# A change to a kernel

A Trainium2 kernel in raw Bass. Each change is traced through the code before it is run; then its result is given, and at the end why.

## The inputs

From the reference program:

~~~python
D_MODEL = 1024
BATCH = 1
SEQ = 256
DEPTH = 2
DN_HEAD_DIM = 128
DN_HEADS = D_MODEL // (2 * DN_HEAD_DIM)
DN_WIDTH = DN_HEADS * DN_HEAD_DIM
DN_CONV = 5
DN_CHUNK = 64
HG_EXPAND = 128
HG_HEAD_DIM = 128
HG_HEADS = D_MODEL // (2 * HG_HEAD_DIM)
HG_KEY_WIDTH = HG_HEADS * HG_EXPAND
HG_VAL_WIDTH = HG_HEADS * HG_HEAD_DIM
HG_CHUNK = 32
D_FF = 2816
FFN_CONV = 3
EPS = 1e-6
IN_SIZES = (3 * DN_WIDTH, DN_WIDTH, 2 * DN_HEADS, 2 * DN_HEADS,
            HG_KEY_WIDTH, HG_KEY_WIDTH, HG_KEY_WIDTH, HG_VAL_WIDTH, HG_VAL_WIDTH,
            D_MODEL, D_MODEL)
IN_COLS = 4 * DN_WIDTH + 4 * DN_HEADS + 3 * HG_KEY_WIDTH + 2 * HG_VAL_WIDTH + 2 * D_MODEL
HEAD_DIM = 64
N_HEADS = D_MODEL // HEAD_DIM
A_KV_HEADS = 4
CMP_BLOCK = 32
CMP_STRIDE = 16
CMP_HIDDEN = 256
SEL_BLOCK = 64
N_SELECT = 16
WINDOW_A = 512
QUERY_BLOCK = 128
B_KV_HEADS = 2
WINDOW_B = 128
N_A_LAYERS = max(1, DEPTH // 2)
CONV_WIDTH = 3
ROPE_THETA = 10000.0
NEG = -1e30
FORCE = 1e6
def setup_inputs(seed=0):
    out = dict(first_inputs(seed))
    for name, value in second_inputs(seed + 1).items():
        if name != "x":
            out[name + "_2"] = value
    return out
def setup_inputs(seed=0):
    import zlib
    import numpy as np
    out = dict(_drawn_inputs(seed))
    spreads = {}
    factors = {'dn_norm': 4.406,
     'hg_norm': 4.816,
     'ffn_conv_bias': 3.147,
     'norm_attn_2': 6.011,
     'norm_ffn_2': 2.77,
     'kv_norm_2': 8.0,
     'b_sinks_2': 9.368,
     'ffn_conv_b_2': 2.82,
     'final_norm_2': 8.061}
    for name, (base, spread) in spreads.items():
        noise = np.random.default_rng([zlib.crc32(name.encode()), seed]).standard_normal(out[name].shape)
        drawn = base * np.exp(spread * noise) if base else spread * noise
        out[name] = jnp.asarray(drawn.astype(out[name].dtype))
    for name, factor in factors.items():
        out[name] = (out[name] * factor).astype(out[name].dtype)
    return out
~~~

## The kernel

This version passes the check below. Parts that the changes do not touch are left out, as marked.

~~~python
import numpy as np
from contextlib import ExitStack
import concourse.bass as bass
from concourse import mybir
F = mybir.dt.float32
R = mybir.dt.float32r
U8 = mybir.dt.uint8
ALU = mybir.AluOpType
ACT = mybir.ActivationFunctionType
AX = mybir.AxisListType.X
NEG = -1e30
EPS = 1e-6
# ... lines 13 to 15 left out
def par_layout():
    at, n = {}, 0
    for name, w in [("mix_norm", 16), ("ffn_norm", 16), ("final_norm", 8), ("norm_attn_2", 16),
# ... lines 19 to 22 left out
        at[name] = n
# ... lines 24 to 37 left out
    def up(self, *key, of=None):
        self.n += self.by
        if key:
            self.value[key] = self.n
        if of is not None:
            of.append((self.h, self.n))
        return self.h, self.by
# ... lines 45 to 47 left out
        key = key if isinstance(key, tuple) else (key,)
# ... lines 49 to 60 left out
    def give(self, *key):
        self.free.append((self.bank[key], key))
# ... lines 63 to 68 left out
class Waits:
    def __init__(self, e):
        self.e, self.seen = e, {}
    def wait_ge(self, h, v):
        if v > self.seen.get(id(h), 0):
            self.seen[id(h)] = v
            self.e.wait_ge(h, v)
# ... lines 76 to 80 left out
def program(nc, a):
    P_AT, P_W = par_layout()
    ctx = ExitStack()
    with ctx:
        def sb(name, w, dt=F):
            return ctx.enter_context(nc.sbuf_tensor(name, [128, w], dt))
        def line(name, by=1):
            lines.append(Line(ctx.enter_context(nc.semaphore(name)), by))
            return lines[-1]
# ... lines 90 to 92 left out
        XH, XL = sb("XH", 2048, R), sb("XL", 2048, R)
        X = sb("X", 2048)
# ... lines 95 to 99 left out
        SM = sb("SM", 512)
        ONES = sb("ONES", 128)
        with nc.sbuf_tensor("SB", [128, 13312], F) as SB:
            pass
        sb("SB_low", 8704)
        XH2, XL2 = sb("XH2", 2048, R), sb("XL2", 2048, R)
        sb("SB_high", 512)
        with nc.sbuf_tensor("SA", [128, 11280], F) as SA:
# ... lines 108 to 114 stand in the diff
        s_mv = line("s_mv_loaded", 16)
        s_w2, s_cd, s_out = line("s_w2_loaded", 16), line("s_cd_loaded", 16), line("s_out_stored", 16)
        def par(name, i=0, n=1):
            return PR[:, P_AT[name] + i:P_AT[name] + i + n]
        def cn(name, w=128):
            return C[:, CN[name]:CN[name] + w]
        def fence(*key):
            return P[key], A[key], V[key]
# ... lines 123 to 126 left out
        WFN, rsT = SM[:, 236:244], SM[:, 244:246]
# ... lines 128 to 131 left out
        NORM = {"m0": ("mix_norm", 0), "m1": ("mix_norm", 8), "f0": ("ffn_norm", 0), "f1": ("ffn_norm", 8),
# ... lines 133 to 150 left out
            for c in range(4):
                plan.append((a[f"w_out{l}"][c], 2048))
        def ffn_plan(up, down):
            for c in range(11):
                plan.append((up[c], 2048))
                plan.append((up[11 + c], 2048))
            for c in range(11):
                plan.append((down[c], 2048))
# ... lines 159 to 165 stand in the diff
            else:
                plan.append((a["a_w_gl"], 8 * 48) if c == 10 else (a["a_w_in"][c], 2048))
        for c in range(4):
            plan.append((a["a_w_out"][c], 2048))
        ffn_plan(a["f2_in0"], a["f2_out0"])
        plan.append((a["b_w_kv"][0], 2048))
        for c in range(4):
            plan.append((a["b_w_q"][c], 2048))
# ... lines 174 to 196 left out
        it, hq = SA[:, 3072:4096], SA[:, 4096:5120]
# ... lines 198 to 259 left out
        KZ, VP = SA[:, 2048:6144], SA[:, 6144:9216]
# ... lines 261 to 269 left out
        hid = SB[:, 10240:10496].rearrange("p (n k g c) -> p n k g c", n=2, k=2, g=4)
# ... lines 271 to 273 left out
        KC = SB[:, 1024:1152]
        KCv = KC.rearrange("p (g r n) -> p g r n", g=4, r=2)
# ... lines 276 to 284 left out
        r1, n1, n2 = (SB[:, 3072 + 256 * i:3328 + 256 * i] for i in range(3))
# ... lines 286 to 291 left out
        def kz(g, r, wd):
            return KZ[:, (g * 2 + r) * 512:(g * 2 + r) * 512 + 512].rearrange("p (x n) -> p x n", x=2)[:, :, 0:wd]
        def kzs(g, r):
            return KZ[:, (g * 2 + r) * 256:(g * 2 + r) * 256 + 256]
        def v_blocks(x, n):
            return VP[:, x * 1536:x * 1536 + n * 192].rearrange("p (b r d) -> p b r d", b=n, r=3)
        def vz(block, r):
            at = block * 192 + (64 if r == 0 else 0)
            return VP[:, at:at + 128]
        def tensor(e):
            w = Waits(e)
# ... lines 303 to 312 left out
            def chunk():
                i = next(use)
                w.wait_ge(*A["w hi", i])
                w.wait_ge(*V["w lo", i])
                return i, half(WH, i), half(WL, i)
# ... lines 318 to 320 left out
            def feat(key, nk=8, st=None, width=256, xh=XH, xl=XL, xo=0, ready=x_halves, opens=None):
                i, wh, wl = chunk()
                for g in range(0, width // 128, 2):
                    p = bank(*key, g // 2)
                    for k in range(nk):
                        if k == 6 and opens is not None:
                            square_sum(opens)
                        x = slice((xo + k) * 256, (xo + k) * 256 + 256)
                        ready(st, xo + k)
                        for j in range(2):
                            s = slice(k * width + (g + j) * 128, k * width + (g + j) * 128 + 128)
                            o = p[:, j * 256:j * 256 + 256]
                            mm(o, wh[:, s], xh[:, x], k == 0 and j == 0, False)
                            mm(o, wh[:, s], xl[:, x], False, False)
                            last = mm(o, wl[:, s], xh[:, x], False, k == nk - 1)
                    last.then_inc(*P.up("ps", *key, g // 2))
                P.note("w", i)
# ... lines 338 to 345 left out
            def tokm(key, st):
                i, wh, wl = chunk()
                p = bank(*key)
                for j in range(2):
                    pairs = []
                    for k in range(8):
                        s, x = slice(k * 256, k * 256 + 256), slice(k * 256 + j * 128, k * 256 + j * 128 + 128)
                        pairs.append((XH[:, x], XL[:, x], wh[:, s], wl[:, s]))
                    last = tri(p[:, j * 256:j * 256 + 256], pairs, st)
                last.then_inc(*P.up("ps", *key))
                P.note("w", i)
# ... lines 357 to 372 left out
            def square_sum(st):
                p = bank("sq", st)
                w.wait_ge(*V["ones"])
                w.wait_ge(*V["sq sum", st, 3])
                mm(p[:, 0:256], ones, SQ[0][:, 0:256], True, False)
                last = mm(p[:, 0:256], ones, SQ[0][:, 256:512], False, True)
                if st == "n":
                    w.wait_ge(*V["sq sum", "n2", 3])
                    mm(p[:, 256:512], ones, SQ2[0][:, 0:256], False, False)
                    last = mm(p[:, 256:512], ones, SQ2[0][:, 256:512], False, True)
                last.then_inc(*P.up("ps", "sq", st))
                ps.give("sq", st)
            def rs_turned(st):
                p = bank(st, "rsT")
                w.wait_ge(*A["rs", st])
                for j in range(2):
                    last = tr(p[:, j * 16:j * 16 + 16], rs[0:16, j * 128:j * 128 + 128], k=16)
                last.then_inc(*P.up("ps", st, "rsT"))
                ps.give(st, "rsT")
            def project(st, after, nxt, xh, xl, xo=0):
                P.note("sq", nxt)
                for c in range(4):
                    feat((st, "out", c), st=after, xh=xh, xl=xl, xo=xo)
                    ps.give(st, "out", c, 0)
                P.note("f0", nxt)
            def mixer(l):
# ... lines 399 to 404 left out
                for c in range(6):
                    feat((st, "qkv", c), st=st, opens=None if c else st)
# ... lines 407 to 413 left out
                for c in range(2):
                    feat((st, "hq", c), st=st)
                    ps.give(st, "hq", c, 0)
                    if c == 0:
                        turned((st, "abT"), 16, abT, V["ab", st])
                        rs_turned(st)
                feat((st, "f", 0), st=st)
                ps.give(st, "abT")
                feat((st, "f", 1), st=st)
# ... lines 423 to 442 left out
                for h in range(4):
# ... lines 444 to 468 left out
                    if h < 2:
                        feat((st, "f", h + 2), st=st)
                    else:
                        tokm((st, "it", h - 2), st)
# ... lines 473 to 524 left out
                def zproj(c):
                    feat((st, "zp", c), st=st)
                    ps.give(st, "zp", c, 0)
                def gate(c):
                    feat((st, "gate", c), st=st)
# ... lines 530 to 608 left out
                def y_halves(_, k):
                    w.wait_ge(*A["y hi", st, k // 2])
                    w.wait_ge(*V["y lo", st, k // 2])
                for c in range(2):
                    feat((st, "bdn", c), 4, width=512, xh=INH, xl=INL, ready=y_halves)
                    for n in range(2):
                        ps.give(st, "bdn", c, n)
                    feat((st, "bhg", c), 4, width=512, xh=INH, xl=INL, xo=4, ready=y_halves)
# ... lines 617 to 619 left out
            def down(st, nxt):
                banks = [bank(st, "down", n) for n in range(4)]
                P.note("sq", nxt)
# ... lines 623 to 642 left out
                P.note("f0", nxt)
            def ffn(st, nxt):
                for c in range(11):
                    feat((st, "a", c), st=st, opens=None if c else st)
                    feat((st, "u", c), st=st)
                    ps.give(st, "a", c, 0)
                    ps.give(st, "u", c, 0)
                P.note("f0", st + "down")
                down(st, nxt)
            def rope_tile(key, src, plain, rot, n=256):
# ... lines 653 to 655 left out
                mm(p[:, 256:256 + n], rot, src, True, True).then_inc(*P.up("ps", *key))
# ... lines 657 to 661 left out
            def nsa():
# ... lines 663 to 671 left out
                def hidden(n, hf):
# ... lines 673 to 675 left out
                    p = ps[st, "hid", n]
# ... lines 677 to 679 left out
                    last.then_inc(*P.up("ps", st, "hid", n, hf))
                    P.note("w", i)
                    if hf:
                        ps.give(st, "hid", n)
                def hidden_turn(n):
                    p = bank(st, "hidT", n)
                    w.wait_ge(*A["hid", st, n])
# ... lines 687 to 692 left out
                    w.wait_ge(*A["k raw", n])
                    for g in range(4):
                        rope_tile((st, "rope k", n, g), kr[:, (g // 2) * 256:(g // 2) * 256 + 256],
                                  (d0, d1)[g % 2], (dr0, dr1)[g % 2])
                def q_chunk(c):
                    feat((st, "q", c), st=st)
                    ps.give(st, "q", c, 0)
                feat((st, "kc"), st=st, opens=st)
# ... lines 701 to 716 stand in the diff
                rope_k(1)
                narrow((st, "gl"), 48, st)
                hidden(1, 1)
                q_chunk(0)
                turned((st, "glT"), 48, glT, V["gl", st])
                ps.give(st, "glT")
                hidden_turn(0)
                hidden_turn(1)
                q_chunk(1)
                p = bank(st, "kcc")
                w.wait_ge(*s_w2["w2"])
# ... lines 728 to 749 left out
                P.note("fs", st)
                def cmp_scores():
                    p = bank(st, "cs")
                    w.wait_ge(*V["KC"])
                    w.wait_ge(*V["rope q", st, 7])
                    for j in range(2):
                        for i in range(8):
                            c = (j * 8 + i) * 32
                            last = mm(p[:, c:c + 32], Q[:, i * 256 + j * 128:i * 256 + j * 128 + 128],
                                      KC[:, i // 2 * 32:i // 2 * 32 + 32], c == 0, True)
# ... lines 760 to 766 left out
                                      PC[:, j * 256 + hf * 128:j * 256 + hf * 128 + 128])
                    last.then_inc(*P.up("ps", st, "pct"))
                    ps.give(st, "pct")
                def scores(h):
                    t_, r, g = h // 2, h % 2, h // 4
                    w.wait_ge(*V["rope q", st, t_])
                    for j in range(2):
                        wd = 128 * (j + 1)
# ... lines 775 to 781 stand in the diff
                            .then_inc(*P.up("ps", st, "sc", h, j))
                def turn(h):
                    pb = PBu[h % 3]
                    w.wait_ge(*V["weighed", st, h])
                    for j in range(2):
                        p, at = bank(st, "tu", h, j), 256 * j
                        for c in range(2 * (j + 1)):
                            last = tr(p[:, c * 128:c * 128 + 128], pb[:, at + c * 128:at + c * 128 + 128])
                        last.then_inc(*P.up("ps", st, "tu", h, j))
                    for j in range(2):
                        ps.give(st, "tu", h, j)
                def av(h):
                    t_, r, g = h // 2, h % 2, h // 4
                    pt = PTu[h % 2]
# ... lines 796 to 802 stand in the diff
                        for x in range(2):
                            for k in range(j + 1):
                                c = 256 * j + (x * (j + 1) + k) * 128
                                last = mm(o, vz(x * 8 + k * 4 + g, r), pt[:, c:c + 128], (r, j, x) == (0, 0, 0), False)
                    if r:
                        w.wait_ge(*V["VCp"])
                        w.wait_ge(*A["PcT"])
                        last = mm(p[:, 0:256], VCp[:, t_ * 128:t_ * 128 + 128], PcT[:, t_ // 4 * 256:t_ // 4 * 256 + 256], False, True)
                    last.then_inc(*P.up("ps", st, "av", h))
                    if r:
                        ps.give(st, "av", t_)
# ... lines 814 to 822 stand in the diff
                            cmp_scores()
                        if h == 4:
                            cmp_turn()
                    if 0 <= h - 2 < 16:
                        turn(h - 2)
                    if h < 16:
                        for j in range(2):
                            ps.give(st, "sc", h, j)
# ... lines 831 to 835 left out
            def swa():
                st = "s"
                feat((st, "kv"), st="sk", xh=XH2, xl=XL2, opens=st)
                ps.give(st, "kv", 0)
                def heads_kv():
                    w.wait_ge(*A["kv"])
                    p = bank(st, "kvT")
                    for j in range(2):
                        last = tr(p[:, j * 128:j * 128 + 128], kv[:, 256 + j * 128:384 + j * 128])
                    last.then_inc(*P.up("ps", st, "kvT"))
# ... lines 846 to 848 left out
                    ps.give(st, "kvT")
                def q_chunk(c):
                    feat((st, "q", c), st=st)
                    ps.give(st, "q", c, 0)
                q_chunk(0)
                rs_turned(st)
                heads_kv()
                q_chunk(1)
                rope_q(st, 0)
                P.note("fs", st)
# ... lines 859 to 865 stand in the diff
                        mm(p[:, 0:128], Q[:, t_ * 256:t_ * 256 + 128], k[:, 0:128], True, False)
                        mm(p[:, 128:384], Q[:, t_ * 256 + 128:t_ * 256 + 256], k, False, False)
                        mm(p[:, 128:256], id16, mp16, False, False)
                        mm(p[:, 0:512].rearrange("p (a b) -> p a b", a=2)[:, :, 0:128], id16,
                           mb16.unsqueeze(1).to_broadcast([128, 2, 128]), False, True).then_inc(*P.up("ps", st, "sc", t_, r))
                def turn(t_):
                    pb = PBu[t_ % 3]
                    w.wait_ge(*V["weighed", st, t_])
                    for r in range(2):
                        p = bank(st, "tu", t_, r)
                        for c in range(3):
                            last = tr(p[:, c * 128:c * 128 + 128], pb[:, r * 384 + c * 128:r * 384 + c * 128 + 128])
                        last.then_inc(*P.up("ps", st, "tu", t_, r))
                    for r in range(2):
                        ps.give(st, "tu", t_, r)
# ... lines 881 to 887 stand in the diff
                        mm(p[:, 0:256], vz(g, r), pt[:, 0:256], r == 0, False)
                        last = mm(p[:, 128:256], vz(2 + g, r), pt[:, 256:384], False, r == 1)
                    last.then_inc(*P.up("ps", st, "av", t_))
                    ps.give(st, "av", t_)
                for t_ in range(8 + 3):
                    if t_ < 8:
                        scores(t_)
# ... lines 895 to 906 left out
            P.note("sq", "m0")
            P.note("f0", "m0")
# ... lines 909 to 916 left out
        def scalar(e):
            w = Waits(e)
# ... lines 919 to 925 left out
            def waits(*pairs):
                for s in pairs:
                    w.wait_ge(*s)
# ... lines 929 to 938 left out
            def chunk():
                at["use"] += 1
                split_to(at["use"] + NWS - 1)
            def square(st, n, added):
                waits(added, *fence("sq", st))
                act(SQ[n], X[:, 512 * n:512 * n + 512], ACT.Square, "sq", st, n)
            def rms(st):
                waits(P["ps", "sq", st], V["eps"], V["nw", st])
                act(rs, ps["sq", st][:, 0:256], ACT.Ln, "ln", st, bias=eps, scale=1.0 / 1024, of=ps.out("sq", st))
                w.wait_ge(*A["ln", st])
                act(rs, rs, ACT.Exp, "rs", st, scale=-0.5)
            def upper(st, n, added, free):
                waits(added, *free)
                for k in (2 * n, 2 * n + 1):
                    s = slice(k * 256, k * 256 + 256)
                    e.mul(halves_of(st)[0][:, s], X[:, s], norm_gain(st, k)).then_inc(*A.up("x hi", st, k))
            def project(st, nxt, free):
                A.note("sq", nxt)
# ... lines 957 to 961 left out
                A.note("f0", nxt)
            def mixer(l):
                st = f"m{l}"
                f0 = fence("f0", st)
                rms(st)
                tables("silu_and_others")
                def finish(c):
                    waits(V["conv", st, c], *f0)
# ... lines 970 to 973 left out
                for c in range(6):
# ... lines 975 to 977 left out
                    waits(V["scaled", st, c], *f0)
# ... lines 979 to 1012 left out
                def logs(c):
# ... lines 1014 to 1016 left out
                    waits(A["f exp", st, c], *(f0 if c < 2 else [V["k out", st, c - 2]]))
# ... lines 1018 to 1031 left out
                for h in range(4):
# ... lines 1033 to 1046 left out
                    if h >= 2:
                        c = h - 2
                        waits(P["ps", st, "it", c], V["rsT", st])
                        for j in range(2):
                            e.mul(v3(it, 2)[:, j, c * 256:c * 256 + 256], v3(ps[st, "it", c][:, :], 2)[:, j], rsT[:, j:j + 1]) \
# ... lines 1052 to 1056 left out
                f2 = fence("f2", st)
# ... lines 1058 to 1123 left out
                f3 = fence("f3", st)
# ... lines 1125 to 1195 left out
            def down(st, nxt):
                A.note("sq", nxt)
                for c in range(9):
                    chunk()
                up = P["f0", st + "down"]
                for n in range(4):
# ... lines 1202 to 1206 left out
                    if nxt == "n":
                        waits(*fence("sq", nxt))
                        for k in (0, 1):
                            s = slice((2 * n + k) * 256, (2 * n + k) * 256 + 256)
                            act(SQ2[n][:, k * 256:k * 256 + 256], X[:, s], ACT.Square, "sq2", n,
                                scale=par("final_norm", 2 * n + k))
# ... lines 1213 to 1217 left out
                A.note("f0", nxt)
            def ffn1(l):
                st = f"f{l}"
                f0 = fence("f0", st)
                rms(st)
                tables("silu_and_others")
                def upper_in(c):
                    waits(V["in", st, c], *f0)
                    cp(INH[:, c * 512:c * 512 + 512], F1[c % 3][:, 512:1024], "in hi", st, c)
                for c in range(11):
                    chunk()
                    b, x, t = F1[c % 3], FR[c % 2], FT[c % 2]
                    waits(V["scaled", st, c, 0], *f0)
# ... lines 1231 to 1247 left out
            def ffn2(l):
                st = f"g{l}"
                f0 = fence("f0", st)
                rms(st)
                tables("silu_and_others")
                def upper_in(c):
                    waits(V["in", st, c], *f0)
                    cp(INH[:, c * 512:c * 512 + 512], F2[c % 3][:, 1024:1536], "in hi", st, c)
                for c in range(11):
                    chunk()
                    b, x, t = F2[c % 3], FR[c % 2], FT[c % 2]
                    for part in range(2):
                        waits(V["scaled", st, c, part], *f0)
# ... lines 1261 to 1278 left out
            def nsa():
                st = "n"
                f0 = fence("f0", st)
                waits(P["ps", "sq", st], *f0)
                act(n1, ps["sq", st][:, 0:256], ACT.Ln, "ln1", bias=eps, scale=1.0 / 1024, of=ps.out("sq", st))
                w.wait_ge(*A["ln1"])
                act(n2, n1, ACT.Exp, "r1 sq", scale=-1.0)
                act(r1, n1, ACT.Exp, "r1", scale=-0.5)
                w.wait_ge(*V["sq2 r1"])
# ... lines 1288 to 1292 left out
                chunk()
                def hidden(n, hf):
                    chunk()
                    if hf:
                        w.wait_ge(*P["ps", st, "hid", n, 1])
                        act(HID[n], ps[st, "hid", n][0:60, 0:256], ACT.Gelu_apprx_tanh, "hid", st, n, of=ps.out(st, "hid", n))
                def k_raw(n):
                    chunk()
# ... lines 1301 to 1308 stand in the diff
                hidden(1, 1)
                tables("exp_and_others")
                for c in range(4):
                    chunk()
                    w.wait_ge(*P["ps", st, "q", c, 0])
                    cp(RAWQ[:, c * 512:c * 512 + 512], ps[st, "q", c, 0][:, :], "q raw", st, c, of=ps.out(st, "q", c, 0))
                    if c == 0:
                        w.wait_ge(*P["ps", st, "glT"])
                        act(gl, v3(ps[st, "glT"][:, 0:96], 2), ACT.Exp, "gl exp", scale=-1.0, of=ps.out(st, "glT"))
                A.note("fs", st)
                fs = fence("fs", st)
# ... lines 1320 to 1326 stand in the diff
                    s, pb = stn[h % 3], PBu[h % 3]
                    waits(*fs)
                    if h > 2:
                        w.wait_ge(*P["ps", st, "tu", h - 3, 1])
                    for i, (j, x, at, wd) in enumerate(parts):
                        w.wait_ge(*V["max", st, h, j])
                        e.activation(pb[:, at:at + wd], ps[st, "sc", h, j][:, x * wd:x * wd + wd], ACT.Exp, bias=s[:, i:i + 1],
# ... lines 1334 to 1337 left out
                    for j in range(2):
                        w.wait_ge(*P["ps", st, "tu", h, j])
                        cp(PTu[h % 2][:, 256 * j:256 + 512 * j], ps[st, "tu", h, j][:, 0:256 + 256 * j], "pt", st, h, of=ps.out(st, "tu", h, j))
                def av(h):
                    t_ = h // 2
                    if h % 2:
                        w.wait_ge(*P["ps", st, "av", h])
# ... lines 1345 to 1352 stand in the diff
                        w.wait_ge(*V["pc in"])
                        o = PC.rearrange("p (h n) -> p h n", n=16)[:, :, 0:15]
                        act(o, o, ACT.Exp, "pc exp")
                    if h == 4:
                        w.wait_ge(*P["ps", st, "pct"])
                        cp(PcT, ps[st, "pct"][:, :], "PcT", of=ps.out(st, "pct"))
                    if 0 <= h - 2 < 16:
# ... lines 1360 to 1363 left out
                project("no", "g0", fs)
            def swa():
                st = "s"
                f0 = fence("f0", st)
                rms(st)
                chunk()
                waits(P["ps", st, "kv", 0], *f0)
# ... lines 1371 to 1377 stand in the diff
                    chunk()
                    w.wait_ge(*P["ps", st, "q", c, 0])
                    cp(RAWQ[:, c * 512:c * 512 + 512], ps[st, "q", c, 0][:, :], "q raw", st, c, of=ps.out(st, "q", c, 0))
                q_raw(0)
                heads_kv()
                tables("exp_and_others")
                q_raw(1)
                A.note("fs", st)
                fs = fence("fs", st)
                def soft(t_):
                    s, pb = sts[t_ % 3], PBu[t_ % 3]
                    waits(*fs)
# ... lines 1390 to 1420 left out
                project("so", "g1", fs)
            w.wait_ge(*s_par["par"])
            tables("natural_log_exp_and_others")
            A.note("sq", "m0")
# ... lines 1425 to 1429 left out
            A.note("f0", "m0")
# ... lines 1431 to 1438 left out
        def vector(e):
            w = Waits(e)
# ... lines 1441 to 1452 left out
            def waits(*pairs):
                for s in pairs:
                    w.wait_ge(*s)
# ... lines 1456 to 1465 left out
            def chunk(n=1):
                for _ in range(n):
                    at["use"] += 1
                    split_to(at["use"] + NWS - 2)
            def lower(st, n):
                xh, xl = halves_of(st)
                for k in (2 * n, 2 * n + 1):
                    s = slice(k * 256, k * 256 + 256)
                    w.wait_ge(*A["x hi", st, k])
                    stt(xl[:, s], X[:, s], norm_gain(st, k), xh[:, s].bitcast(F), ALU.mult, ALU.subtract, "x lo", st, k)
            def squares(st, n, tiles=SQ, name=None, key="sq"):
# ... lines 1477 to 1479 left out
                w.wait_ge(*A[(key, st, n) if key == "sq" else (key, n)])
                if n > 1:
                    w.wait_ge(*V["sq sum", name, n - 1])
                tt(tiles[0], tiles[0], tiles[n], ALU.add, "sq sum", name, n)
            def added(st, n, bank, half_=False):
                s = slice(n * 512, n * 512 + 512)
                w.wait_ge(*P["ps", *bank])
                if half_:
                    stt(X[:, s], ps[bank][:, :], 0.5, X[:, s], ALU.mult, ALU.add, "x", st, n, of=ps.out(*bank))
                else:
                    tt(X[:, s], X[:, s], ps[bank][:, :], ALU.add, "x", st, n, of=ps.out(*bank))
            def project(st, nxt, half_=False):
                V.note("sq", nxt)
# ... lines 1493 to 1498 left out
                V.note("f0", nxt)
# ... lines 1500 to 1502 left out
            def turn_rs(st, by):
                w.wait_ge(*P["ps", st, "rsT"])
                ts(rsT, ps[st, "rsT"][:, 0:32].rearrange("p (j n) -> p j n", j=2)[:, :, 0], by, None, ALU.mult, None, "rsT", st,
                   of=ps.out(st, "rsT"))
# ... lines 1507 to 1535 left out
            def mixer(l):
                st = f"m{l}"
                f0 = fence("f0", st)
                waits(A["rs", st], *f0)
# ... lines 1540 to 1562 left out
                for c in range(2):
                    chunk()
                    scaled(hq[:, c * 512:c * 512 + 512], (st, "hq", c, 0), "hq", st, c)
                    if c == 0:
                        turn_rs(st, 128.0 ** -0.5)
# ... lines 1568 to 1571 left out
                def forget(c):
                    E_ = HT[c % 2][0]
                    waits(P["ps", st, "f", c, 0], *(f0 if c < 2 else [V["k out", st, c - 2]]))
# ... lines 1575 to 1599 left out
                waits(P["ps", st, "abT"], *f0)
# ... lines 1601 to 1619 left out
                waits(V["g", st], *f0, *(P["ps", st, "l2", n] for n in range(4)))
# ... lines 1621 to 1652 left out
                f2 = fence("f2", st)
# ... lines 1654 to 1754 left out
                f3 = fence("f3", st)
# ... lines 1756 to 1818 left out
            def down(st, nxt):
                V.note("sq", nxt)
# ... lines 1821 to 1835 left out
                V.note("f0", nxt)
# ... lines 1837 to 1845 left out
            def ffn1(l):
                st = f"f{l}"
                waits(A["rs", st], *fence("f0", st))
# ... lines 1849 to 1877 left out
            def ffn2(l):
                st = f"g{l}"
                waits(A["rs", st], *fence("f0", st))
# ... lines 1881 to 1912 left out
            def scale_x(st, wname, factors, out):
                for k in range(8):
                    s = slice(k * 256, k * 256 + 256)
                    stt(out[:, s], X[:, s], par(wname, k), factors, ALU.mult, ALU.mult, "x", st, k // 2)
            def rope_q(st, c):
                for i in (2 * c, 2 * c + 1):
# ... lines 1919 to 1923 left out
                    tt(tmp, ps[key][:, 256:512], SINq, ALU.mult, "q rot", st, i, of=ps.out(*key))
                    tt(Q[:, s], RAWQ[:, s], COSq, ALU.mult, "q rot", st, i)
                    w.wait_ge(*V["q rot", st, i])
                    tt(Q[:, s], Q[:, s], tmp, ALU.add, "rope q", st, i)
            def rope_k(bank, out, i, *key):
                p, tmp, a_ = ps[bank], TMP[:, (i % 2) * 256:(i % 2) * 256 + 256], KA[:, (i % 2) * 256:(i % 2) * 256 + 256]
                w.wait_ge(*P["ps", *bank])
                tt(tmp, p[:, 256:512], SINr, ALU.mult, "k rot", *key, of=ps.out(*bank))
                tt(a_, p[:, 0:256], COSr, ALU.mult, "k rot", *key, of=ps.out(*bank))
                w.wait_ge(*V["k rot", *key])
                for r in range(2):
                    h = slice(64 * r, 64 * r + 64)
                    tt(out[r][h], a_[h], tmp[h], ALU.add, *key)
            def angles(st):
                waits(A["rs", st], *fence("f0", st))
                tt(COSr, COS, rs, ALU.mult, "angles", st)
# ... lines 1940 to 1949 stand in the diff
                tt(n2, n2, ps["sq", st][:, 256:512], ALU.mult, "sq2 r1", of=ps.out("sq", st))
                waits(A["ln2"], A["ln1"])
                tt(n1, n1, n2, ALU.add, "ln sum")
# ... lines 1953 to 1966 stand in the diff
                        w.wait_ge(*P["ps", st, "cx", n, g])
                        pv = ps[st, "cx", n, g][:, 0:256].rearrange("p (i q) -> p q i", q=16)
                        tt(cxv[n][0:64, :, g * 15:g * 15 + 15], pv[0:64, :, 0:15], pe[0:64], ALU.add, of=ps.out(st, "cx", n, g))
                        tt(cxv[n][64:128, :, g * 15:g * 15 + 15], pv[64:128, :, 1:16], pe[64:128], ALU.add, "cx", st, n,
                           of=ps.out(st, "cx", n, g))
                def hidden_turn(n):
                    w.wait_ge(*P["ps", st, "hidT", n])
                    cp(hid[:, n, :, :, 0:15], ps[st, "hidT", n][:, 0:120].rearrange("p (k g c) -> p k g c", k=2, g=4), "hidT", n,
                       of=ps.out(st, "hidT", n))
                def keys(n):
                    for g in range(4):
                        if n or g:
                            w.wait_ge(*V["rope k", n if g else 0, g - 1 if g else 3])
                        rope_k((st, "rope k", n, g), [kz(g, r, 256)[:, n] for r in range(2)], g, "rope k", n, g)
# ... lines 1981 to 1990 stand in the diff
                w.wait_ge(*V["rope k", 1, 3])
                e.memset(PC, 0.0).then_inc(*V.up("PC 0"))
                chunk()
# ... lines 1994 to 2008 stand in the diff
                for kt in range(2):
                    for hf in range(2):
                        cp(hidE[:, (2 * kt + hf) * 128:(2 * kt + hf) * 128 + 128].rearrange("p (g r c) -> p g r c", g=2, r=4),
                           hid[:, 1, kt, 2 * hf:2 * hf + 2].unsqueeze(2).to_broadcast([128, 2, 4, 16]), "hidE")
                chunk()
                w.wait_ge(*P["ps", st, "kcc"])
                cp(kcr, ps[st, "kcc"][:, 0:64], "kcr", of=ps.out(st, "kcc"))
                w.wait_ge(*V["rope k", 1, 3])
                rope_q(st, 0)
                waits(P["ps", st, "vcc"], s_mv["mv"], A["r1"])
                for hf in range(2):
                    tt(VCp[:, hf * 512:hf * 512 + 512].rearrange("p (t c) -> p t c", t=4),
                       ps[st, "vcc"][:, hf * 128:hf * 128 + 128].unsqueeze(1).to_broadcast([128, 4, 128]),
                       MV.rearrange("p (t c) -> p t c", t=4), ALU.mult, "VCp", of=ps.out(st, "vcc"))
                chunk()
                cc = C[:, CN_CC:CN_CC + 15].unsqueeze(1).to_broadcast([128, 4, 15])
                cs = C[:, CN_CS:CN_CS + 15].unsqueeze(1).to_broadcast([128, 4, 15])
                w.wait_ge(*P["ps", st, "kcrot"])
# ... lines 2027 to 2033 stand in the diff
                rope_q(st, 1)
                chunk()
                rope_q(st, 2)
                V.note("fs", st)
                fs = fence("fs", st)
                def cmp_soft(part):
                    o4 = pcv[:, :, :, 0:15]
# ... lines 2041 to 2063 left out
                def tops(h):
# ... lines 2065 to 2067 left out
                    for j in range(2):
                        wd = 128 * (j + 1)
                        waits(P["ps", st, "sc", h, j], *fs)
# ... lines 2071 to 2078 left out
                    w.wait_ge(*V["inv g", st, h])
                    for i, (j, x, at_, wd) in enumerate(parts):
                        ts(pb[:, at_:at_ + wd], pb[:, at_:at_ + wd], s[:, 8 + i:9 + i], None, ALU.mult, None, "weighed", st, h)
                def av(h):
                    t_ = h // 2
                    if h % 2:
                        s = slice(t_ * 256, t_ * 256 + 256)
                        w.wait_ge(*A["o hi", st, t_])
# ... lines 2087 to 2093 stand in the diff
                    if h < 16:
                        tops(h)
                    if 2 <= h < 4:
                        cmp_soft(h - 2)
                    if 0 <= h - 1 < 16:
                        weigh(h - 1)
                    if h >= 3:
                        av(h - 3)
                project("no", "g0")
# ... lines 2103 to 2116 stand in the diff
                w.wait_ge(*V["rope ks", 1])
                rope_q(st, 0)
                V.note("fs", st)
                fs = fence("fs", st)
                def tops(t_):
                    s = sts[t_ % 3]
                    if t_ > 2:
                        w.wait_ge(*V["weighed", st, t_ - 3])
                    for r in range(2):
                        p = ps[st, "sc", t_, r]
                        waits(P["ps", st, "sc", t_, r], *fs)
# ... lines 2128 to 2168 left out
            tt(WFN, par("final_norm", 0, 8), par("norm_attn_2", 0, 8), ALU.mult, "wfn")
            V.note("sq", "m0")
# ... lines 2171 to 2176 left out
            V.note("f0", "m0")
# ... lines 2178 to 2186 left out
            scale_x("fin2", "final_norm_2", rs, dst)
        def sync(e):
            w = Waits(e)
# ... lines 2190 to 2201 left out
            for n in range(4):
                e.dma_start(X[:, 512 * n:512 * n + 512], a["xt"][:, 512 * n:512 * n + 512]).then_inc(*s_x[n].up("x"))
# ... lines 2204 to 2207 left out
            for i in range(2, len(plan)):
                if i in CD_LOADS:
                    st = CD_LOADS[i]
                    for s in fence("f0", st):
                        w.wait_ge(*s)
                    e.dma_start(CD, a["cd"]).then_inc(*s_cd.up(st))
                    if st == "n":
                        e.dma_start(W2, a["cmp_w2"]).then_inc(*s_w2.up("w2"))
                        e.dma_start(MV, a["mv"]).then_inc(*s_mv.up("mv"))
                load(i)
# ... lines 2218 to 2224 stand in the diff
        for s in lines:
            s.restart()
        block = ctx.enter_context(nc.Block())
        @block.sync
        def _(e):
            sync(e)
        @block.tensor
        def _(e):
            tensor(e)
        @block.scalar
        def _(e):
            scalar(e)
# ... lines 2237 to 2242 stand in the diff
    s, t = p[:, None], p[None, :]
    cn = np.zeros((128, CN_W), f)
    def put(name, m):
        cn[:, CN[name]:CN[name] + 128] = m
    put("ident", s == t)
    put("TU", s <= t)
    put("TL", s >= t)
    put("MF", np.where(s <= t, 0, NEG))
# ... lines 2251 to 2254 left out
    rot = (s == swap[None, :]).astype(f)
    put("ROT", rot)
# ... lines 2257 to 2269 left out
    mk = np.zeros((128, 3, 7, 128), f)
    for lv in range(7):
        b = 2 << lv
        same = s // b == t // b
# ... lines 2274 to 2284 left out
def layout(i):
# ... lines 2286 to 2292 left out
    a["par"] = np.ascontiguousarray(np.concatenate([
        fm(i["mix_norm"]), fm(i["ffn_norm"]), fm(i["final_norm"]), fm(i["norm_attn_2"]), fm(i["norm_ffn_2"]),
# ... lines 2295 to 2318 left out
    w1 = i["a_cmp_w1_2"][0].reshape(2, 2, 2, 8, 64, 256)
    a["cmp_w1"] = np.ascontiguousarray(w1.transpose(0, 2, 1, 4, 3, 5)).reshape(4, 128, 2048)
    w2 = i["a_cmp_w2_2"][0].reshape(2, 2, 128, 64)
    w2 = np.stack([w2, w2], axis=3)
    a["cmp_w2"] = np.ascontiguousarray(w2.transpose(2, 0, 1, 3, 4)).reshape(128, 512)
# ... lines 2324 to 2336 left out
~~~

## The check

Each version is built for the chip and then run in the instruction-level simulator with its race detector on. The run must end, and the outputs must be finite and agree with the reference within bounds. A version can fail by a data race, a semaphore race, a deadlock, NaN or inf, wrong values, a read of memory that it has not written, or a refusal by the build. The simulator fills memory that was never written with NaN and refuses most reads of bytes that still belong to an earlier tile. The race detector takes semaphore waits and drains, with what follows from them, as order. Queue order serves between TensorE's matmuls and transposes, except in the row-tile case below; on another engine it does not order a compute instruction's write after an earlier compute instruction's read, whatever the distance. It also counts as data races, when nothing orders them, two engines on one PSUM bank and 32-partition quadrant, reads included; two matmuls from different row tiles of one tiling mode into one bank and quadrant; and two Pool instructions in which different Q7 cores both read or both write the same 16 partitions, the cores being counted from each operand's start partition. A wait on an engine's compute instruction covers its earlier compute instructions. Most reads of SBUF or PSUM bytes last written under another tensor's name are refused, padding included.

## Change 1, to the kernel above

~~~diff
--- before.py
+++ after.py
@@ -108,7 +108,7 @@
             pass
         INH, INL = sb("INH", 22 * 256, R), sb("INL", 22 * 256, R)
         ps = Banks([ctx.enter_context(nc.psum_tensor(f"PS{i}", [128, 512], F)) for i in range(8)])
-        P, A, V = line("s_pe_group_done"), line("s_act_done"), line("s_dve_done")
+        P, A, V, G = (line(f"s_{name}_done") for name in ("pe_group", "act", "dve", "pool"))
         s_x = [line(f"s_x_loaded{i}", 16) for i in range(4)]
         s_par, s_cn, s_mk = line("s_par_loaded", 16), line("s_cn_loaded", 16), line("s_mk_loaded", 16)
         s_raw = [line(f"s_raw_loaded{i}", 16) for i in range(NRAW)]
@@ -159,7 +159,7 @@
         for l in range(2):
             mix_plan(l)
             ffn_plan(a[f"w_up{l}"], a[f"w_down{l}"])
-        for c in [4, 5, 6, "w0", 8, "w1", "w2", 10, "w3", 0, 1, 2, 3, 7, 9]:
+        for c in [4, 5, 6, 8, "w0", "w1", "w2", 10, "w3", 0, 1, 2, 3, 7, 9]:
             if c in ("w0", "w1", "w2", "w3"):
                 as_is.add(len(plan))
                 plan.append((a["cmp_w1"][int(c[1])], 2048))
@@ -701,16 +701,16 @@
                 ps.give(st, "kc", 0)
                 feat((st, "vc"), st=st)
                 ps.give(st, "vc", 0)
-                rs_turned(st)
                 for n in range(2):
                     bank(st, "hid", n)
                 feat((st, "k", 0), st=st)
                 ps.give(st, "k", 0, 0)
                 cmp_in(0, kc_raw, V["kc raw"])
+                feat((st, "k", 1), st=st)
+                ps.give(st, "k", 1, 0)
                 cmp_in(1, vc_raw, V["vc raw"])
                 hidden(0, 0)
-                feat((st, "k", 1), st=st)
-                ps.give(st, "k", 1, 0)
+                rs_turned(st)
                 rope_k(0)
                 hidden(0, 1)
                 hidden(1, 0)
@@ -775,7 +775,7 @@
                         p = bank(st, "sc", h, j)
                         w.wait_ge(*V["rope k", 0, g])
                         w.wait_ge(*V["rope k", 1, g])
-                        w.wait_ge(*V["KZ 0", st])
+                        w.wait_ge(*G["KZ 0", st])
                         o = v3(p[:, 0:2 * wd], 2)
                         mm(o, Q[:, t_ * 256 + j * 128:t_ * 256 + j * 128 + 128], kz(g, r, wd), True, False)
                         mm(o[:, :, wd - 128:wd], id16, mb16.unsqueeze(1).to_broadcast([128, 2, 128]), False, True) \
@@ -796,7 +796,7 @@
                     p = bank(st, "av", t_) if r == 0 else ps[st, "av", t_]
                     w.wait_ge(*A["v", 0])
                     w.wait_ge(*A["v", 1])
-                    w.wait_ge(*V["VP 0", st])
+                    w.wait_ge(*G["VP 0", st])
                     w.wait_ge(*A["pt", st, h])
                     for j in range(2):
                         o = p[:, j * 128:j * 128 + 128]
@@ -814,9 +814,9 @@
                 for h in range(16 + 3):
                     if h < 16:
                         scores(h)
-                        if h < 2:
-                            tokm((st, "v", h), st)
-                            ps.give(st, "v", h)
+                        if 1 <= h < 3:
+                            tokm((st, "v", h - 1), st)
+                            ps.give(st, "v", h - 1)
                         if h == 0:
                             rope_q(st, 3)
                         if h == 1:
@@ -859,7 +859,7 @@
                 def scores(t_):
                     w.wait_ge(*V["rope q", st, t_])
                     w.wait_ge(*V["rope ks", 1])
-                    w.wait_ge(*V["KZ 0", st])
+                    w.wait_ge(*G["KZ 0", st])
                     for r in range(2):
                         p, g = bank(st, "sc", t_, r), t_ // 4
                         k = kzs(g, r)
@@ -881,7 +881,7 @@
                 def av(t_):
                     p, g = bank(st, "av", t_), t_ // 4
                     w.wait_ge(*A["vs"])
-                    w.wait_ge(*V["VP 0", st])
+                    w.wait_ge(*G["VP 0", st])
                     w.wait_ge(*A["pt", st, t_])
                     for r in range(2):
                         pt = PTu[t_ % 2][:, r * 384:r * 384 + 384]
@@ -1301,8 +1301,8 @@
                     w.wait_ge(*P["ps", st, "k", n, 0])
                     cp((ks_raw, kw_raw)[n], ps[st, "k", n, 0][:, :], "k raw", n, of=ps.out(st, "k", n, 0))
                 k_raw(0)
+                k_raw(1)
                 hidden(0, 0)
-                k_raw(1)
                 hidden(0, 1)
                 hidden(1, 0)
                 chunk()
@@ -1320,7 +1320,7 @@
                 def values(x):
                     chunk()
                     pv = ps[st, "v", x][:, :].rearrange("p (j g d) -> p j g d", j=2, g=4)
-                    waits(P["ps", st, "v", x], V["rsT", st], V["VP 0", st], *fs)
+                    waits(P["ps", st, "v", x], V["rsT", st], G["VP 0", st], *fs)
                     for j in range(2):
                         e.mul(v_blocks(x, 8)[:, 4 * j:4 * j + 4, 1], pv[:, j], rsT[:, j:j + 1]).then_inc(*A.up("v", x, of=ps.out(st, "v", x)))
                 def soft(h):
@@ -1345,8 +1345,8 @@
                         cp(XH2[:, t_ * 256:t_ * 256 + 256], ps[st, "av", t_][:, 0:256], "o hi", st, t_, of=ps.out(st, "av", t_))
                         A.note("x hi", "no", t_)
                 for h in range(16 + 3):
-                    if h < 2:
-                        values(h)
+                    if 1 <= h < 3:
+                        values(h - 1)
                     if h < 16:
                         soft(h)
                     if h == 3:
@@ -1371,7 +1371,7 @@
                 cp(kv, ps[st, "kv", 0][:, :], "kv", of=ps.out(st, "kv", 0))
                 def heads_kv():
                     pv = ps[st, "kvT"][:, 0:256].rearrange("p (j g d) -> p j g d", j=2, g=2)
-                    waits(P["ps", st, "kvT"], V["rsT", st], V["VP 0", st])
+                    waits(P["ps", st, "kvT"], V["rsT", st], G["VP 0", st])
                     for j in range(2):
                         e.mul(v_blocks(0, 4)[:, 2 * j:2 * j + 2, 1], pv[:, j], rsT[:, j:j + 1]).then_inc(*A.up("vs", of=ps.out(st, "kvT")))
                 def q_raw(c):
@@ -1940,10 +1940,6 @@
                 tt(SINr, SIN, rs, ALU.mult, "angles", st)
                 stt(COSq, COS, 0.125, rs, ALU.mult, ALU.mult, "angles", st)
                 stt(SINq, SIN, 0.125, rs, ALU.mult, ALU.mult, "angles", st)
-            def no_keys(st, n):
-                k = KZ[:, 0:4 * n].rearrange("p (g r n) -> p g r n", r=2, n=n // (2 if n > 512 else 1))
-                for r in range(2):
-                    e.memset(k[64 - 64 * r:128 - 64 * r, :, r], 0.0).then_inc(*V.up("KZ 0", st))
             def nsa():
                 st = "n"
                 waits(A["r1 sq"], *fence("f0", st))
@@ -1953,14 +1949,8 @@
                 angles(st)
                 chunk()
                 scaled(kc_raw, (st, "kc", 0), "kc raw")
-                no_keys(st, 1024)
                 chunk()
                 scaled(vc_raw, (st, "vc", 0), "vc raw")
-                turn_rs(st, 1.0)
-                w.wait_ge(*A["r1"])
-                scale_x("fin1", "final_norm", r1, X)
-                e.memset(KC, 0.0).then_inc(*V.up("KC 0"))
-                e.memset(SB[:, 10240:10496], 0.0).then_inc(*V.up("hid 0"))
                 def cmp_in(n):
                     pe = par("pe_k" if n == 0 else "pe_v", 0, 16).unsqueeze(2).to_broadcast([128, 16, 15])
                     for g in range(4):
@@ -1981,10 +1971,13 @@
                 w.wait_ge(*V["angles", st])
                 chunk()
                 cmp_in(0)
+                chunk()
                 cmp_in(1)
                 chunk()
-                chunk()
-                w.wait_ge(*V["KZ 0", st])
+                w.wait_ge(*A["r1"])
+                scale_x("fin1", "final_norm", r1, X)
+                turn_rs(st, 1.0)
+                w.wait_ge(*G["KZ 0", st])
                 keys(0)
                 chunk(2)
                 keys(1)
@@ -1994,15 +1987,12 @@
                 w.wait_ge(*P["ps", st, "gl"])
                 tt(glT, ps[st, "gl"][0:48, 0:256], rs[0:48, :], ALU.mult, "gl", st, of=ps.out(st, "gl"))
                 chunk()
-                w.wait_ge(*P["ps", st, "hid", 1, 1])
-                for r in (0, 2):
-                    e.memset(VP[:, :].rearrange("p (b r d) -> p b r d", r=3, d=64)[:, :, r], 0.0).then_inc(*V.up("VP 0", st))
                 chunk()
                 w.wait_ge(*A["gl exp"])
                 ts(gl, gl, 1.0, None, ALU.add, None, "gl den")
                 w.wait_ge(*V["gl den"])
                 e.reciprocal(gl, gl).then_inc(*V.up("gl"))
-                w.wait_ge(*V["hid 0"])
+                w.wait_ge(*G["hid 0"])
                 hidden_turn(0)
                 hidden_turn(1)
                 w.wait_ge(*V["hidT", 1])
@@ -2027,7 +2017,7 @@
                 tt(v3(tmpc, 4)[:, :, 0:15], v3(ps[st, "kcrot"][:, 0:64], 4)[:, :, 0:15], cs, ALU.mult, "kc rot", of=ps.out(st, "kcrot"))
                 w.wait_ge(*V["kcr"])
                 tt(v3(KCc, 4)[:, :, 0:15], v3(kcr, 4)[:, :, 0:15], cc, ALU.mult, "kc rot")
-                waits(V["kc rot"], V["KC 0"])
+                waits(V["kc rot"], G["KC 0"])
                 for r_ in range(2):
                     h = slice(64 * r_, 64 * r_ + 64)
                     tt(KCv[h, :, r_, 0:15], v3(KCc, 4)[h, :, 0:15], v3(tmpc, 4)[h, :, 0:15], ALU.add, "KC")
@@ -2087,7 +2077,7 @@
                         low(XL2[:, s], ps[st, "av", t_][:, 0:256], XH2[:, s], "o lo", st, t_, of=ps.out(st, "av", t_))
                         V.note("x lo", "no", t_)
                 for h in range(16 + 3):
-                    if h < 2:
+                    if 1 <= h < 3:
                         chunk()
                     if h == 1:
                         rope_q(st, 3)
@@ -2103,14 +2093,11 @@
             def swa():
                 st = "s"
                 angles(st)
-                no_keys(st, 256)
-                for r in (0, 2):
-                    e.memset(v_blocks(0, 4)[:, :, r], 0.0).then_inc(*V.up("VP 0", st))
                 ts(nsink, par("sinks", 0, 16), -1.0, None, ALU.mult, None, "nsink")
                 chunk()
                 chunk()
                 turn_rs(st, 1.0)
-                waits(V["angles", st], V["KZ 0", st])
+                waits(V["angles", st], G["KZ 0", st])
                 for g in range(2):
                     rope_k((st, "rope k", g), [kzs(g, r) for r in range(2)], g, "rope ks", g)
                 chunk()
@@ -2218,7 +2205,28 @@
             w.wait_ge(*V["x", "fin2", 3])
             e.dma_start(a["out"], dst).then_inc(*s_out.up("out"))
             w.wait_ge(*s_out["out"])
-        for count in (tensor, scalar, vector, sync):
+        def gpsimd(e):
+            w = Waits(e)
+            def zeros(out, *key):
+                e.memset(out, 0.0).then_inc(*G.up(*key))
+            def no_keys(st, n):
+                k = KZ[:, 0:4 * n].rearrange("p (g r n) -> p g r n", r=2, n=n // (2 if n > 512 else 1))
+                for r in range(2):
+                    zeros(k[64 - 64 * r:128 - 64 * r, :, r], "KZ 0", st)
+            for s in (*fence("f0", "n"), P["ps", "sq", "n"]):
+                w.wait_ge(*s)
+            zeros(SB[:, 10240:10496], "hid 0")
+            zeros(KC, "KC 0")
+            no_keys("n", 1024)
+            w.wait_ge(*P["ps", "n", "hid", 1, 1])
+            for r in (0, 2):
+                zeros(VP[:, :].rearrange("p (b r d) -> p b r d", r=3, d=64)[:, :, r], "VP 0", "n")
+            for s in fence("f0", "s"):
+                w.wait_ge(*s)
+            no_keys("s", 256)
+            for r in (0, 2):
+                zeros(v_blocks(0, 4)[:, :, r], "VP 0", "s")
+        for count in (tensor, scalar, vector, gpsimd, sync):
             count(Blank())
         ps.dry = False
         ps.restart()
@@ -2237,6 +2245,9 @@
         @block.vector
         def _(e):
             vector(e)
+        @block.gpsimd
+        def _(e):
+            gpsimd(e)
 def constants():
     p = np.arange(128)
     f = np.float32
~~~

### Trace

1. Hunks, in order.
- New semaphore line `G` (`s_pool_done`), step 1.
- Plan: chunk 8 moves before `"w0"`.
- Tensor `nsa`: `feat((st,"k",1))` moves between the two `cmp_in` calls, and `rs_turned` moves after `hidden(0, 0)`; banks `k`, `cx`, `rsT`.
- Tensor waits on `KZ 0` and `VP 0` move from `V` to `G` (four places).
- Tensor `tokm((st,"v",..))` moves from h=0,1 to h=1,2.
- Scalar: `k_raw(1)` before `hidden(0, 0)`; `values` at h=1,2; `VP 0` from `G` (two places).
- Vector: `no_keys` and the memsets of `KC`, `hid` and `VP` are removed; `scale_x` and `turn_rs` move later; one `chunk()` moves; waits go to `G`; loop chunks at h=1,2.
- Vector `swa`: memsets removed.
- New `gpsimd` stream: memsets of `SB[:, 10240:10496]`, `KC`, `KZ` halves and `VP` stripes; added to the dry count and to the block.

2. Chunk order. The plan is now 4, 5, 6, 8, w0, w1, w2, 10, w3. Tensor consumes kc, vc, k0, k1, hidden(0,0), hidden(0,1), hidden(1,0), gl, hidden(1,1), which matches. Scalar has `k_raw(0)`, `k_raw(1)`, `hidden(0, 0)`, each with one `chunk()`, so its count is unchanged. Vector keeps three `chunk()` calls between the wait on `V["angles", st]` and `keys(0)`. Chunks 7 and 9 are still consumed in order, one trip later on all three engines. The indices agree.

3. Can the moved `feat((st,"k",1))` deadlock? It needs `V["w lo", i]` for the fourth use. Vector's new `chunk()` follows `cmp_in(0)`, which needs only the tensor `cmp_in(0)` issued before that `feat`. Vector `cmp_in(1)` comes after that `chunk()`, and tensor `cmp_in(1)` after the `feat`, so no cycle forms here. Eight banks exist: `hid` 0 and 1 are held, while `kc`, `vc` and `k` are given back at once. The `Banks` body and the tensor `cmp_in` are left out.

4. `rs_turned` and `turn_rs`. Tensor issues `rs_turned` after `hidden(0, 0)`, which needs the w0 chunk. Vector reaches `turn_rs` after the `chunk()` behind `cmp_in(1)`. The reader of `rsT` in `values` still waits `V["rsT", st]`. In the loop, `tokm` at h=1 needs its chunk: scalar `values(0)` calls `chunk()` at h=1, after `soft(0)`, which needs `scores(0)` only. The first reader `av(0)` runs at h=3 and waits `A["v", 1]`, raised at h=2.

5. `scale_x("fin1", ...)` writes `X` later than before. It still follows `w.wait_ge(*A["r1"])`, which comes after the square sum, and so after every scalar read of `X` for stage n. A later write adds no hazard against earlier readers. The later readers are vector instructions behind many waits on `V` values above it.

6. Operand legality on Pool. All targets are SBUF and fp32. The starts are partition 0 or 64, with 64 or 128 partitions. `memset` is a listed GpSimd operation in the Trainium skill, "GPSIMD Engine Reference". `KZ[:, 0:4096]` for n=1024 splits as g=4, r=2, n=512; for n=256, 1024 columns split as g=2, r=2, n=256. `VP` has 3072 columns = 16×3×64. The shapes are the ones vector used.

7. Are Pool's writes ordered against the other engines? The first wait is `fence("f0","n")` plus `P["ps","sq","n"]`. The `P` wait covers all earlier matmuls, and `square_sum("n")` itself waited `V["sq sum","n2",3]`, so the `SQ` tiles are finished before Pool writes. The offsets of the earlier tenants of `SB` and `SA` are left out. For the readers:
- `hid`: `w.wait_ge(*G["hid 0"])` precedes `hidden_turn`.
- `KC`: `waits(V["kc rot"], G["KC 0"])`.
- `KZ`: `G["KZ 0", st]` precedes `keys(0)` and `scores`.
- `VP`: the memset keeps `P["ps","n","hid",1,1]`, the wait removed from vector along with the block.

`up` overwrites `value[key]`, so each key holds its last increment: hid 0 = 1, KC 0 = 2, KZ 0 n = 4, VP 0 n = 6, KZ 0 s = 8, VP 0 s = 10. Only Pool increments `G`, by 1, so no wait can be met by another engine's increment.

8. Pool instructions against each other. Between memsets 1 to 4 stands no wait on `G`. The Trainium skill, "GPSIMD Engine Reference", warns that consecutive Pool instructions are no barrier between Q7 cores: each core begins the next instruction when its own share ends. The check counts as a race two Pool instructions in which different cores both write the same 16 partitions, with cores counted from each operand's start partition. Working it out:
- 1, `hid`: partitions 0–127, start 0; core k has 16k to 16k+15.
- 2, `KC`: the same mapping as 1, so no conflict with it.
- 3, r=0: `k[64 - 64 * r:128 - 64 * r]` = `k[64:128]`, start 64. Partitions 64–79 count as core 0, up to 112–127 as core 3.
- 4, r=1: `k[0:64]`, start 0, cores 0–3; disjoint from 3 and in the same mapping as 1 and 2.

Instructions 1 and 2 write partitions 64–79 with core 4, and instruction 3 writes them with core 0.

9. Does anything order 2 before 3? `zeros` only increments. `no_keys` holds no wait. The waits ahead of the group are on `P`, `A` and `V` values that none of these memsets feed. The bytes differ (`SB` against `SA`), but the rule as stated is on the 16 partitions, with no condition on bytes; it lists even two reads as a conflict. So 2 and 3 form an unordered pair on every schedule.

10. The later pairs. Memset 5 on `VP` (start 0, 128 partitions) follows `P["ps","n","hid",1,1]`. Tensor has not waited on `G` by then. Its chunk waits reach vector splits issued after `w.wait_ge(*G["KZ 0", st])` only if the lookahead `NWS` allows, and that constant is left out. In `swa` nothing is in doubt: memset 7 (`k[64:128]`, start 64) is followed by 8 and then by 9 on `v_blocks(0, 4)` over 128 partitions with no wait between them. That gives a second pair with core 0 against core 4 on partitions 64–79.

11. Weighing. Chunk order, bank use and the cross-engine waits hold on the printed lines. The first fault met should be the unordered pair `zeros(KC, "KC 0")` and the `k[64:128]` memset at the start of stage n, certain on every schedule. The same pattern in `swa` comes second. The remaining doubt is whether the detector also demands overlapping bytes; the stated rule does not. The run is expected to stop on a data race.

Verdict before the run: it fails with a data race (chance of passing: 14 in 100).

### Result

The version failed with a data race.

~~~text
RaceCondition: Serialization hazard (Pool instruction with Q7 core 4 writing SBUF partitions 64-79 then Pool instruction with Q7 core 0 writing SBUF partitions 64-79): the earlier instruction is Pool instruction #6 and engine Pool is only synchronized with Pool instructions through #4 when the current instruction issues; two Q7 cores both reading, or both writing, the same 16 SBUF partitions at the same time can corrupt data and hang the Pool engine (seen on trn2 hardware). Make the Pool engine wait for the earlier instruction's completion before it issues the current one.
Earlier instruction:
I-19219 :  PL Memset out=[dt.float32@SB_set+1024:[[13312, 128], [1, 128]]] mode=Const constant=0  update:S[s_pool_done]++1
Current instruction:
I-19220 :  PL Memset out=[dt.float32@SA_set+723968:[[11280, 64], [1024, 4], [1, 512]]] mode=Const constant=0  update:S[s_pool_done]++1
~~~

## Trying a fix

Steps 8 and 9 found it. The earlier memset, `SB_set+1024` over 128 partitions, is `zeros(KC, "KC 0")`, core 4 on 64-79; the current one, over 64 partitions, is `k[64:128]`, core 0. Pool must wait for `G` wherever the core mapping changes, in stage `s` too.

~~~diff
--- before.py
+++ after.py
@@ -2218,5 +2218,7 @@
             zeros(SB[:, 10240:10496], "hid 0")
             zeros(KC, "KC 0")
+            w.wait_ge(*G["KC 0"])
             no_keys("n", 1024)
+            w.wait_ge(*G["KZ 0", "n"])
             w.wait_ge(*P["ps", "n", "hid", 1, 1])
             for r in (0, 2):
@@ -2224,5 +2226,7 @@
             for s in fence("f0", "s"):
                 w.wait_ge(*s)
+            w.wait_ge(*G["VP 0", "n"])
             no_keys("s", 256)
+            w.wait_ge(*G["KZ 0", "s"])
             for r in (0, 2):
                 zeros(v_blocks(0, 4)[:, :, r], "VP 0", "s")
~~~

Waits for 2, 4, 8 and 10 are not all needed: the patch waits for 2, 4, 6 and 8, each already issued by Pool, so none can deadlock. Inside each group the cores agree or the partitions are disjoint. The remaining risk is memory reuse on left-out lines, chiefly in stage `s`, where Pool follows only `fence("f0", "s")` and not the square sum that vector's memsets followed. That leaves a pass likely. Chance of passing: 80 in 100.

The patched version passed the check.

The run confirms that the waits on `KC 0` and on `KZ 0` of stage `s` cure both certain pairs, though not on a chip. "wherever the core mapping changes" is too wide: the two halves inside `no_keys` are disjoint and get no wait. The wait on `VP 0` is likely spare, since tensor's `av` waits for it before stage `s`. The wait on `KZ 0` of stage `n` is likely spare too, for a reason given in the hindsight. The feared memory reuse in `s`, a guess at left-out lines, raised nothing.

## Why change 1 failed

The deciding rule comes from the check: Q7 cores are counted from each operand's start partition, and two Pool instructions in which different cores write the same 16 partitions need an order, even on different bytes. Before the change these memsets ran on VectorE, where no Q7 rule applies. The Trainium skill, "GPSIMD Engine Reference", says that consecutive Pool instructions are no barrier between cores. This pair was not run on a chip.

The trace in hindsight. Steps 8 and 9 decided it, and the message names their pair. It also settles step 11's doubt: the tensors differ, so overlapping bytes are not required. The second fault, in `swa`, was not reached; the patched version orders it with the wait on `KZ 0` of stage `s`. Steps 3, 5, 7 and 10 rested in part on left-out lines. Since the patched version adds nothing but four waits on Pool, its run bears out steps 2 to 7 with those waits in place. Whether memset 5 was already ordered through `NWS` stays open, but step 10 missed another path, through the PSUM banks. Before `hidden(1, 1)`, tensor's two `rope_k` calls and `gl` take nine tiles, while `hid` 1 holds one of the eight banks. So one of them must reuse the bank of an earlier `rope k` tile, which vector's `keys(0)` or `keys(1)` reads only after `w.wait_ge(*G["KZ 0", st])`. That likely ordered memset 5 without the patch. The body of `bank` is left out, and no run without the patch's wait shows it.

To carry over. When instructions move from VectorE to GpSimd, list the start partition and partition range of each operand. If two instructions both read or both write the same 16 partitions with different cores, because the operands start at different partitions, look for an order between them, even when the tensors differ. That order can be Pool's own wait on the first one's completion semaphore, or a wait on another engine's instruction that itself came after that completion.
